# A change to a kernel

A Trainium2 kernel in raw Bass. Each change is traced through the code before it is run; then its result is given, and at the end why.

## The inputs

From the reference program:

~~~python
D_MODEL = 1024
BATCH = 1
SEQ = 256
DEPTH = 2
CHUNK = 64
N_META = 16
SB_HEADS = 8
SB_HEAD_DIM = 64
SB_WIDTH = SB_HEADS * SB_HEAD_DIM
CONV_CH = D_MODEL // 2
CONV_K = 31
D_FF = 2816
Q_BLOCK = 128
NORM_EPS = 1e-6
LN_EPS = 1e-5
IN_SIZES = [SB_WIDTH, SB_WIDTH, SB_WIDTH, CONV_CH, CONV_CH, D_MODEL, D_MODEL]
IN_SPLITS = [int(s) for s in np.cumsum(IN_SIZES)[:-1]]
IN_WIDTH = int(sum(IN_SIZES))
N_MIXERS = 4
RMS_EPS = 1e-6
D_FF_2 = ((8 * D_MODEL // 3 + 255) // 256) * 256
DA_HEAD_DIM = 64
DA_HEADS = D_MODEL // (2 * DA_HEAD_DIM)
DA_QBLOCK = 128
RT_HEADS = 4
RT_KEY_DIM = D_MODEL // RT_HEADS
RT_VAL_DIM = 2 * RT_KEY_DIM
RT_CHUNK = 128
SG_WIDTH = 3 * D_MODEL
SG_GROUPS = 8
SG_CHUNK = 128
LRU_WIDTH = ((4 * D_MODEL // 3 + 255) // 256) * 256
LRU_BLOCK = 128
LRU_BLOCKS = LRU_WIDTH // LRU_BLOCK
CONV_WIDTH = 4
RG_C = 8.0
_drawn_inputs = setup_inputs
def setup_inputs(seed=0):
    out = dict(first_inputs(seed))
    for name, value in second_inputs(seed + 1).items():
        if name != "x":
            out[name + "_2"] = value
    return out
def setup_inputs(seed=0):
    import zlib
    import numpy as np
    out = dict(_drawn_inputs(seed))
    spreads = {}
    factors = {'ffn1_norm_2': 3.791,
     'ffn2_norm_2': 5.923,
     'da_q_gain_2': 4.668,
     'da_k_gain_2': 5.247,
     'da_subln_2': 10.688,
     'rt_subln_2': 58.0}
    for name, (base, spread) in spreads.items():
        noise = np.random.default_rng([zlib.crc32(name.encode()), seed]).standard_normal(out[name].shape)
        drawn = base * np.exp(spread * noise) if base else spread * noise
        out[name] = __import__('jax').numpy.asarray(drawn.astype(out[name].dtype))
    for name, factor in factors.items():
        out[name] = (out[name] * factor).astype(out[name].dtype)
    return out
~~~

## The kernel

This version passes the check below. Parts that the changes do not touch are left out, as marked.

~~~python
import math
from contextlib import ExitStack
import numpy as np
import concourse.bass as bass
from concourse import mybir
D = 1024
KD = D // 128
META = 16
SEQ = 256
T = META + SEQ
FF = 2816
FT = FF // 128
HALF = FT // 2
K8 = KD * 128
K11 = HALF * 128
RING = 4
X_PARTS = 4
X_TILES = KD // X_PARTS
CONV_K = 31
CH = 4
SB_HEADS = 8
DA_HEADS = 8
# ... lines 23 to 27 left out
FINAL = PHASES.index("final")
LAST_MIX = FINAL - 2
STREAM = {
    "ffn": [(2 * FT, K8), (2 * KD, K11)],
    "mix": [(36, K8), (8, K8), (8, K8)],
    "da": [(24, K8), (8, K8)],
# ... lines 34 to 40 stand in the diff
        out.append(dict(P=p, P8=p8, P11=p11, A=a, F=f))
        for count, cols in STREAM[kind]:
            p += count
            if cols == K8:
                p8 += count
# ... lines 46 to 64 left out
PLACE = [*(t for c in CONV_ORDER for t in (12 + c, 16 + c)), *range(8, 12), *QK_PLACE, *range(28, 36), *range(20, 28)]
FIRST_PANELS = 16
IN_PANELS = 36
A_SLOT, B_SLOT, V_SLOT, Q_SLOT, K_SLOT, G_SLOT = 12, 16, 8, 0, 4, 20
# ... lines 69 to 71 left out
    both = [t for pair in zip(b, a[lead:]) for t in pair]
# ... lines 73 to 79 left out
MIX_BANKS = 3
V_BANKS = (6, 7, 5)
TAP_BANK = 3
FOUR_BANKS = 4 * RT_HEADS + 8
TAP_RING = 4
# ... lines 85 to 93 stand in the diff
    ALU = mybir.AluOpType
    ACT = mybir.ActivationFunctionType
    AX = mybir.AxisListType
    ctx = ExitStack()
    with ctx:
        def sb(name, shape, dt=f32, where=None):
            return (where or ctx).enter_context(nc.sbuf_tensor(name, shape, dt))
        def sem(name):
            return ctx.enter_context(nc.semaphore(name))
        raw = sb("raw", [128, RING, K11])
        whi = sb("whi", [128, RING, K11], f32r)
        wlo = sb("wlo", [128, RING, K11], f32r)
        h = sb("h", [128, KD, T])
        u_hi = sb("u_hi", [128, KD, T], f32r)
        u_lo = sb("u_lo", [128, KD, T], f32r)
        sq = sb("sq", [128, T])
        ssq = sb("ssq", [128, T])
        R = sb("R", [128, T])
        epsilons = sb("epsilons", [128, 3])
        rms_eps, ln_eps, one = (epsilons[:, i:i + 1] for i in range(3))
        consts = sb("consts", [128, CONSTS, 128])
        mean_d, mean_512, mean_128, mean_64, ident, ones_f, tri_f = (consts[:, i, :] for i in range(7))
# ... lines 116 to 160 left out
        with ExitStack() as area:
            dist = sb("dist", [128, 384], f32, area)
            dist_r = sb("dist_r", [128, 384], f32r, area)
            slope_r = sb("slope_r", [128, DA_HEADS, 128], f32r, area)
            dqk = sb("dqk", [128, 2, 2, SEQ], f32, area)
            dsq = sb("dsq", [128, 2, SEQ], f32, area)
            drq = sb("drq", [128, 2, SEQ], f32, area)
# ... lines 168 to 176 stand in the diff
            da_ = sb("da_", [128, 384], f32, area)
            dT_hi = sb("dT_hi", [128, 2, 384], f32r, area)
# ... lines 179 to 183 left out
            dy_hi = sb("dy_hi", [128, DA_HEADS, SEQ], f32r, area)
            dy_lo = sb("dy_lo", [128, DA_HEADS, SEQ], f32r, area)
# ... lines 186 to 206 left out
        bank = [ctx.enter_context(nc.psum_tensor(f"bank{i}", [128, 512], f32)) for i in range(6)]
# ... lines 208 to 210 left out
        raw_loaded = [sem(f"raw_loaded{i}") for i in range(RING)]
        hi_ready, lo_ready, panel_used = sem("hi_ready"), sem("lo_ready"), sem("panel_used")
        a_evac = sem("a_evac")
        h_done, u_hi_ready, u_ready = sem("h_done"), sem("u_hi_ready"), sem("u_ready")
# ... lines 215 to 232 left out
        m_hi_ready, m_ready, gate_done = (sem(s) for s in ("m_hi_ready", "m_ready", "gate_done"))
        r2_log, d_ro_log, d_rq_log, r_ro_log = (
            sem(s) for s in ("r2_log", "d_ro_log", "d_rq_log", "r_ro_log"))
        qk_hi_ready, qk_ready, vt_full, v_hi_ready, v_ready = (
            sem(s) for s in ("qk_hi_ready", "qk_ready", "vt_full", "v_hi_ready", "v_ready"))
        z_full, az_done, e_done, l_done, nlk_done = (
            sem(s) for s in ("z_full", "az_done", "e_done", "l_done", "nlk_done"))
        lk_hi_ready, lk_ready, c_full = (sem(s) for s in ("lk_hi_ready", "lk_ready", "c_full"))
        at_hi_ready, at_ready = (sem(s) for s in ("at_hi_ready", "at_ready"))
# ... lines 242 to 249 stand in the diff
            sem(s) for s in ("d_t_full", "d_T_hi", "d_T_ready", "d_av_full", "d_o_done", "d_osq"))
        d_osum, d_ro_done, d_on_done, d_y_hi, d_y_ready = (
            sem(s) for s in ("d_osum", "d_ro_done", "d_on_done", "d_y_hi", "d_y_ready"))
        r_vt_full, r_v_hi, r_v_ready, r_qk_hi, r_qk_ready, r_s_full = (
            sem(s) for s in ("r_vt_full", "r_v_hi", "r_v_ready", "r_qk_hi", "r_qk_ready", "r_s_full"))
        r_dec, r_at_done, r_at_hi, r_at_ready, r_av_full, r_o_done = (
            sem(s) for s in ("r_dec", "r_at_done", "r_at_hi", "r_at_ready", "r_av_full", "r_o_done"))
        r_osq, r_osum, r_ro_done, r_on_done = (sem(s) for s in ("r_osq", "r_osum", "r_ro_done", "r_on_done"))
# ... lines 258 to 265 left out
        def products(pe, out, slot, k, x_hi, x_lo, first, last):
            w_h, w_l = whi[:, slot, k * 128:k * 128 + 128], wlo[:, slot, k * 128:k * 128 + 128]
            pe.matmul(out, w_h, x_hi, start=first, stop=False)
            pe.matmul(out, w_h, x_lo, start=False, stop=False)
            return pe.matmul(out, w_l, x_hi, start=False, stop=last)
        def act_split(act, n, it=0):
            if not isinstance(it, int) or n < PANELS:
                act.wait_ge(raw_loaded[n % RING], 16 * (n // RING + 1) + 16 * it)
                if n >= RING:
                    act.wait_ge(panel_used, n - RING + 1 + RING * it)
                act.activation(whi[:, n % RING, 0:COLS[n]], raw[:, n % RING, 0:COLS[n]],
                               ACT.Copy).then_inc(hi_ready, 1)
        def dve_split(dve, n, it=0):
            if not isinstance(it, int) or n < PANELS:
                dve.wait_ge(hi_ready, n + 1 + RING * it)
                dve.tensor_tensor(wlo[:, n % RING, 0:COLS[n]], raw[:, n % RING, 0:COLS[n]],
                                  whi[:, n % RING, 0:COLS[n]], ALU.subtract).then_inc(lo_ready, 1)
# ... lines 283 to 309 left out
        def pool_update(pool, y):
# ... lines 311 to 317 left out
            for f in range(KD):
# ... lines 319 to 323 left out
                else:
                    pool.wait_ge(ssq_done, KD * n + f)
                    pool.tensor_tensor(sq[:, win(y)], h[:, f, win(y)], h[:, f, win(y)],
                                       ALU.mult).then_inc(sq_done, 1)
                    pool.wait_ge(sq_done, (KD - 1) * (n - 1) + f)
                    pool.tensor_tensor(ssq[:, win(y)], ssq[:, win(y)], sq[:, win(y)],
                                       ALU.add).then_inc(ssq_done, 1)
                    if y == FINAL:
                        pool.wait_ge(gsq_done, f + 1)
                        if f > 1:
                            pool.wait_ge(gssq_done, f - 1)
# ... lines 335 to 341 stand in the diff
            return 0 if t <= RT_HEADS else 1
        def panel_bank(j):
# ... lines 344 to 369 left out
        def act_rsqrt(act, out, src, eps, log_done, count, done):
            act.activation(out, src, ACT.Ln, bias=eps).then_inc(log_done, 1)
            act.wait_ge(log_done, count)
            act.activation(out, out, ACT.Exp, scale=-0.5).then_inc(done, 1)
# ... lines 374 to 409 left out
        def _(pe):
# ... lines 411 to 436 left out
            def out_proj(y, n0, per_tile, tiles, x, ready, count, N, lag=3):
                group = RING // per_tile
                with pe.Fori(0, KD // group) as it:
                    for j in range(group):
                        pe.wait_ge(h_done, KD * (y + 1) + j - 1 + group * it)
                        for q in range(per_tile):
                            n = n0 + per_tile * j + q
                            pe.wait_ge(lo_ready, n + 1 + RING * it)
                            for k in range(tiles):
                                K, last = q * tiles + k, per_tile * tiles - 1
                                if j == 0 and (K == 0 or K > last - lag):
                                    pe.wait_ge(ready, count - (lag if K == 0 else last - K))
                                mm = products(pe, bank[4 + j % 2][:, 0:N], n % RING, k, *x(K),
                                              K == 0, K == last)
                            mm.then_inc(panel_used, 1)
            def mix(y, l):
                b = BASE[y]
                P, A = b["P"], b["A"]
# ... lines 455 to 486 left out
                def transpose_v():
                    pe.wait_ge(const_loaded, CONST_LOADS * 16)
                    pe.wait_ge(a_evac, A + 12)
                    vf = proj[:, :, :].rearrange("p a t -> p (a t)")
                    for bk, s0 in zip(V_BANKS, KEY_AT):
                        for f in range(4):
                            at = (V_SLOT + f) * T + s0
                            mm = pe.transpose(bank[bk][:, f * 128:f * 128 + 128], vf[:, at:at + 128], ident)
                        mm.then_inc(vt_full, 1)
# ... lines 496 to 541 left out
                for part in range(2):
                    for p in range(4):
# ... lines 544 to 548 left out
                        for ff in range(2):
                            g = 36 + 8 * part + 2 * p + ff
                            pe.wait_ge(a_evac, A + g - MIX_BANKS + 1)
                            for k in range(4):
# ... lines 553 to 556 left out
                                mm = products(pe, bank[g % MIX_BANKS][:, 0:N2], n % RING, 4 * ff + k, x_hi,
# ... lines 558 to 561 left out
            def in_panel2(y, j, acc=None):
                b = BASE[y]
                acc = j if acc is None else acc
                pe.wait_ge(lo_ready, b["P"] + j + 1)
                pe.wait_ge(a_evac, b["A"] + acc - (1 if acc < FOUR_BANKS + 2 else 3))
                for k in range(KD):
                    if j == 0 and k in (0, KD - 2, KD - 1):
                        pe.wait_ge(u_ready, u_base(y) + (KD - 2 if k == 0 else k + 1))
                    mm = products(pe, bank[panel_bank(acc)][:, 0:SEQ], (b["P"] + j) % RING, k, u_hi[:, k, META:T],
                                  u_lo[:, k, META:T], k == 0, k == KD - 1)
                mm.then_inc(panel_used, 1)
            def da(y):
# ... lines 574 to 580 stand in the diff
                        if k0 == 0:
                            pe.wait_ge(lo_ready, n + 1)
                        for k in range(k0, k1):
                            first = f % 2 == 0 and k == 0
                            w_h, w_l = (w[:, n % RING, k * 128:k * 128 + 128] for w in (whi, wlo))
                            for i, (w, x) in enumerate(((w_h, dy_hi), (w_h, dy_lo), (w_l, dy_hi))):
                                mm = pe.matmul(bank[f // 2][:, SEQ * (f % 2):SEQ * (f % 2) + SEQ], w, x[:, k, :],
                                               start=(first and i == 0), stop=(k == KD - 1 and i == 2),
                                               skip_group_check=True)
                        if k1 == KD:
                            mm.then_inc(panel_used, 1)
# ... lines 592 to 594 left out
                              start=True, stop=True).then_inc(d_qksum, 1)
                def scores(hd):
# ... lines 597 to 602 stand in the diff
                        for n, (qq, kk) in enumerate(((dn_hi, dn_hi), (dn_hi, dn_lo), (dn_lo, dn_hi))):
                            for m in range(2):
                                rows = slice(64 * m, 64 * m + 64)
                                pe.matmul(bank[6 + m][:, c0:c0 + w],
                                          qq[rows, 0, 128 * i:128 * i + 128], kk[rows, 1, 0:w],
                                          start=(i == 0 and n == 0), stop=False, skip_group_check=True)
                    for m in range(2):
                        mm = pe.matmul(bank[6 + m][:, 0:384], slope_r[:, hd, :], dist_r[:, :],
                                       start=False, stop=True, skip_group_check=True)
                    mm.then_inc(d_s_full, 1)
                def transpose_a(hd):
                    pe.wait_ge(d_a_done, 2 * (hd + 1))
                    if hd >= 1:
                        pe.wait_ge(d_T_ready, hd)
# ... lines 617 to 703 stand in the diff
                def v_panel(hd, q):
                    n = b["P"] + 8 * hd + 4 + q
                    pe.wait_ge(lo_ready, n + 1)
                    if q == 0 and hd >= 1:
                        pe.wait_ge(r_v_ready, 2 * hd)
                    for kk in range(2):
                        k = 2 * q + kk
                        w_h, w_l = (w[:, n % RING, 512 * kk:512 * kk + 512] for w in (whi, wlo))
                        for i in range(2):
                            tok = slice(META + 128 * i, META + 128 * i + 128)
                            pe.matmul(bank[2 + i][:, :], u_hi[:, k, tok], w_h, start=(k == 0), stop=False)
                            pe.matmul(bank[2 + i][:, :], u_lo[:, k, tok], w_h, start=False, stop=False)
                            mm = pe.matmul(bank[2 + i][:, :], u_hi[:, k, tok], w_l, start=False, stop=(k == KD - 1))
# ... lines 717 to 719 left out
                for t in range(RT_HEADS + 2):
                    for c in range(8):
# ... lines 722 to 727 left out
                        if t == 0 and c == 1:
                            for i in range(2):
                                mm = pe.matmul(bank[6][:, 2 * i:2 * i + 2], ssq[:, META + 128 * i:META + 128 * i + 128],
# ... lines 731 to 784 left out
        def _(act):
# ... lines 786 to 793 left out
            act_split(act, 1)
            act_split(act, 2)
            for f in range(KD):
                act.activation(x_square(f), h[:, f, :], ACT.Square).then_inc(x_sq_done, 1)
                if f == 3:
                    act_split(act, 3)
# ... lines 800 to 809 stand in the diff
                    for q in range(per_tile):
                        act_split(act, n0 + per_tile * f + q + RING)
            def ffn(y):
                b, W = BASE[y], win(y)
# ... lines 814 to 841 left out
            def mix(y, l):
                b = BASE[y]
                P, A, H = b["P"], b["A"], SB_HEADS * l
# ... lines 845 to 861 left out
                def panel(j):
                    act_split(act, P + j + RING)
                    if 12 <= j < 20:
                        f = (j - 12) // 2
                        act.wait_ge(a_evac, A + j + 1)
                        act.activation(qk[:, f if j % 2 else 8 + f, :], proj[:, PLACE[j], :],
                                       ACT.Copy).then_inc(qk_hi_ready, 1)
# ... lines 869 to 888 left out
                for t in range(SB_HEADS + 3):
# ... lines 890 to 940 left out
                    if t == NORM_HEAD + 1:
                        for c in range(CH):
                            act.wait_ge(yn_done, CH * l + c + 1)
                            act.activation(proj[:, A_SLOT + c, W2], proj[:, A_SLOT + c, W2], ACT.Silu,
                                           scale=conv_w(l, c, CONV_K + 1), bias=conv_w(l, c, CONV_K + 2))\
# ... lines 946 to 962 left out
            def da(y):
                b = BASE[y]
                P, A = b["P"], b["A"]
                act_norm(act, y)
                def normed_hi(hd):
                    act.wait_ge(d_on_done, hd + 1)
                    act.activation(dy_hi[:, hd, :], don[:, hd % 2, :], ACT.Copy).then_inc(d_y_hi, 1)
# ... lines 970 to 978 stand in the diff
                              d_rq_log, hd + 1, d_rq_done)
                def weights_high(hd):
                    act.wait_ge(d_t_full, hd + 1)
                    act.activation(dT_hi[:, hd % 2, :], bank[5][:, 0:384], ACT.Copy).then_inc(d_T_hi, 1)
                def exps(hd):
                    act.wait_ge(d_nmax, 2 * (hd + 1))
                    for i, (c0, w) in enumerate(((0, 128), (128, 256))):
                        for m in range(2):
                            j = 2 * i + m
                            act.activation(dp[:, m, c0:c0 + w], bank[6 + m][:, c0:c0 + w], ACT.Exp,
                                           bias=dst[:, 4 + j:5 + j], accum_out=dst[:, 8 + j:9 + j])\
                               .then_inc(d_exps, 1)
                def qk_high(hd):
                    act.wait_ge(d_n_done, 2 * (hd + 1))
                    if hd >= 1:
# ... lines 994 to 1000 stand in the diff
                    act.wait_ge(d_o_done, hd + 1)
                    if hd >= 2:
                        act.wait_ge(d_osum, hd - 1)
                    act.activation(dosq[:, hd % 2, :], do_[:, hd % 2, :], ACT.Square).then_inc(d_osq, 1)
# ... lines 1005 to 1060 stand in the diff
                act_norm(act, y)
                def gated_hi(j):
                    act.wait_ge(r_p_done, j + 1)
                    act.activation(ry_hi[:, j, :], rp[:, j % 2, :], ACT.Copy).then_inc(r_y_hi, 1)
                for t in range(RT_HEADS + 2):
                    for c in range(8):
# ... lines 1067 to 1070 left out
                        if 1 <= t <= RT_HEADS and c == 0:
# ... lines 1072 to 1076 left out
                            act.activation(rdec[:, :], rdist[:, :], ACT.Exp,
                                           scale=math.log(1.0 - 2.0 ** (-5 - hd))).then_inc(r_dec, 1)
# ... lines 1079 to 1126 left out
        def _(dve):
# ... lines 1128 to 1138 left out
            dve.tensor_tensor(sl[:, :, :], sl[:, :, :], gt[:, :, :], ALU.add).then_inc(x_sum, 1)
            dve.wait_ge(x_sum, 3)
            dve.tensor_tensor(ssq[:, :], sl[:, 0, :], sl[:, 1, :], ALU.add).then_inc(ssq_done, KD)
# ... lines 1142 to 1148 stand in the diff
                    dve.wait_ge(panel_used, n0 + (f // 2 * 2 + 2 if sources and f < RING else per_tile * (f + 1)))
                    dve.scalar_tensor_tensor(out=h[:, f, W], in0=src, scalar=factor,
                                             in1=h[:, f, W], op0=ALU.mult, op1=ALU.add).then_inc(h_done, 1)
                    if per_tile == 1 and f > 0:
                        dve_update(dve, y + 1, f - 1)
# ... lines 1154 to 1160 stand in the diff
                W = win(y)
                dve.wait_ge(R_sq_ready, 1)
                dve.tensor_tensor(R_sq[:, W], R_sq[:, W], NORM[:, SEQ:2 * SEQ], ALU.mult).then_inc(R2_mean, 1)
                dve.wait_ge(R_ready, norm_count(y) + 1)
                dve.wait_ge(R2_ready, 1)
                dve.tensor_tensor(R[:, W], R2[:, W], R_sq[:, W], ALU.mult).then_inc(R_joined, 1)
                dve.wait_ge(lam_exp, 1)
                dve.scalar_tensor_tensor(out=lam2[:, 2:3], in0=lam2[:, 1:2], scalar=LAM_INIT, in1=lam2[:, 0:1],
                                         op0=ALU.subtract, op1=ALU.subtract).then_inc(lam_step, 1)
                dve.wait_ge(R_joined, 1)
            def ffn(y):
                b, N, W = BASE[y], width(y), win(y)
# ... lines 1173 to 1192 left out
                            tile(b["P"] + 2 * p, b["A"] + 2 * p, b["F"] + p, 2 * it + p, p, it, False)
# ... lines 1194 to 1200 left out
                        tile(b["P"] + 2 * p, b["A"] + 2 * p, b["F"] + p, p, p, 0, False, split=(p == 1))
                with dve.Fori(2 if y == FINAL + 1 else (1 if y == 0 else 0), FT // 2 - 1) as it:
                    for p in range(2):
                        tile(b["P"] + 2 * p, b["A"] + 2 * p, b["F"] + p, 2 * it + p, p, it, False)
                for p in range(2):
                    f = FT - 2 + p
                    tile(b["P"] + 2 * f, b["A"] + 2 * f, b["F"] + f, f, p, 0, True)
                out_proj(y, b["P"] + 2 * FT, 2, 0.5, N)
            def mix(y, l):
                b = BASE[y]
                P, A, H = b["P"], b["A"], SB_HEADS * l
# ... lines 1212 to 1214 left out
                def read_out(j):
                    dve.wait_ge(panel_used, P + j + 1)
                    cols = T if j < 20 else N2
                    src, dst = bank[j % MIX_BANKS][:, 0:cols], proj[:, PLACE[j], T - cols:T]
                    if 12 <= j < 20 and j % 2 == 0:
                        dve.scalar_tensor_tensor(out=dst, in0=src, scalar=64 ** -0.5, in1=R[:, :],
                                                 op0=ALU.mult, op1=ALU.mult).then_inc(a_evac, 1)
                    else:
                        dve.tensor_tensor(dst, src, R[:, T - cols:T], ALU.mult).then_inc(a_evac, 1)
                    dve_split(dve, P + j + RING)
# ... lines 1225 to 1250 left out
                def panel(j):
                    read_out(j)
                    if 13 <= j < 21:
                        qk_lo(j - 13)
# ... lines 1255 to 1326 left out
                for p in range(4):
# ... lines 1328 to 1338 left out
                    for f in (2 * p, 2 * p + 1):
                        dve.wait_ge(m_hi_ready, KD * l + f + 1)
                        dve.tensor_tensor(qk[:, KD + f, W2], proj[:, G_SLOT + f, W2], qk[:, f, W2],
                                          ALU.subtract).then_inc(m_ready, 1)
                dve_split(dve, P + 43 + RING)
                out_proj(y, P + 44, 1, 1.0, N2)
            def da(y):
                b = BASE[y]
# ... lines 1347 to 1374 stand in the diff
                    dve.tensor_reduce(dst[:, 6:8], pair67[:, :, 128:384], AX.X, ALU.max, negate=True).then_inc(d_nmax, 1)
                def qk_normed(hd):
                    dve.wait_ge(d_rq_done, hd + 1)
                    for i, g in enumerate((q_gain, k_gain)):
                        dve.scalar_tensor_tensor(out=dn[:, i, :], in0=dqk[:, hd % 2, i, :], scalar=g,
                                                 in1=drq[:, i, :], op0=ALU.mult,
                                                 op1=ALU.mult).then_inc(d_n_done, 1)
                def qk_low(hd):
                    dve.wait_ge(d_n_hi, hd + 1)
                    dve.tensor_tensor(dn_lo[:, :, :], dn[:, :, :], dn_hi[:, :, :], ALU.subtract).then_inc(d_n_ready, 1)
                def weights(hd):
# ... lines 1386 to 1396 left out
                    for i, (c0, w) in enumerate(((0, 128), (128, 256))):
                        dve.wait_ge(d_t1, 2 * hd + i + 1)
                        dve.scalar_tensor_tensor(out=da_[:, c0:c0 + w], in0=dp[:, 0, c0:c0 + w],
                                                 scalar=dst[:, 12 + 2 * i:13 + 2 * i], in1=dt1[:, c0:c0 + w],
                                                 op0=ALU.mult, op1=ALU.add).then_inc(d_a_done, 1)
                def weights_low(hd):
                    dve.wait_ge(d_T_hi, hd + 1)
                    dve.tensor_tensor(dT_lo[:, hd % 2, :], bank[5][:, 0:384], dT_hi[:, hd % 2, :], ALU.subtract)\
                       .then_inc(d_T_ready, 1)
                def out_copy(hd):
                    dve.wait_ge(d_av_full, hd + 1)
                    if hd >= 2:
                        dve.wait_ge(d_osq, hd - 1)
# ... lines 1410 to 1470 stand in the diff
                dve.wait_ge(R_ready, norm_count(y) + 1)
                def normed(f):
                    dve.scalar_tensor_tensor(out=ro[:, f, :], in0=ro[:, f, :], scalar=rt_gain(f), in1=rro[:, :],
                                             op0=ALU.mult, op1=ALU.mult).then_inc(r_on_done, 1)
                def gated(j):
                    dve.wait_ge(r_silu, j + 1)
                    dve.wait_ge(r_on_done, 4 * (j // 4 + 1))
                    dve.tensor_tensor(rp[:, j % 2, :], ro[:, j, :], rsg[:, j % 2, :], ALU.mult).then_inc(r_p_done, 1)
# ... lines 1479 to 1618 left out
CONSTS = 10
# ... lines 1620 to 1631 left out
def kernel(**inputs):
# ... lines 1633 to 1637 left out
    def panels(w, tiles):
        K, F = w.shape
# ... lines 1640 to 1644 left out
    p8, p11 = [], []
# ... lines 1646 to 1648 left out
    for l in range(2):
        feed_forward(x["ffn1_w_gate"][l], x["ffn1_w_up"][l], x["ffn1_w_down"][l])
        w = panels(x["w_in"][l], 8)
        p8.append(w[PLACE])
        p8.extend([pairs(x["w_conv_out"][l]), pairs(x["w_attn_out"][l]), panels(x["w_out"][l], 8)])
        feed_forward(x["ffn2_w_gate"][l], x["ffn2_w_up"][l], x["ffn2_w_down"][l])
    for l in range(2):
        w = x["ffn1_w_in_2"][l]
# ... lines 1657 to 1663 stand in the diff
            for hd in range(RT_HEADS):
                p8.append(w[[2 * hd, 2 * hd + 1, 8 + 2 * hd, 9 + 2 * hd]])
                v = x["rt_w_in_2"][0][:, 2048 + 512 * hd:2560 + 512 * hd]
                p8.append(v.reshape(4, 2, 128, 512).transpose(0, 2, 1, 3).reshape(4, 128, K8))
            p8.append(w[32:48])
# ... lines 1669 to 1696 left out
~~~

## The check

Each version is built for the chip and then run in the instruction-level simulator with its race detector on. The run must end, and the outputs must be finite and agree with the reference within bounds. A version can fail by a data race, a semaphore race, a deadlock, NaN or inf, wrong values, a read of memory that it has not written, or a refusal by the build. The simulator fills memory that was never written with NaN and refuses most reads of bytes that still belong to an earlier tile. The race detector takes semaphore waits and drains, with what follows from them, as order. Queue order serves between TensorE's matmuls and transposes, except in the row-tile case below; on another engine it does not order a compute instruction's write after an earlier compute instruction's read, whatever the distance. It also counts as data races, when nothing orders them, two engines on one PSUM bank and 32-partition quadrant, reads included; two matmuls from different row tiles of one tiling mode into one bank and quadrant; and two Pool instructions in which different Q7 cores both read or both write the same 16 partitions, the cores being counted from each operand's start partition. A wait on an engine's compute instruction covers its earlier compute instructions. Most reads of SBUF or PSUM bytes last written under another tensor's name are refused, padding included.

## Change 1, to the kernel above

~~~diff
--- before.py
+++ after.py
@@ -34,7 +34,7 @@
     "rt": [(48, K8), (16, K8)],
     "final": [],
 }
-ACCS = {"ffn": 2 * FT, "mix": 36 + 16, "da": 24, "rt": 32, "final": 0}
+ACCS = {"ffn": 2 * FT, "mix": 36 + 16, "da": 16, "rt": 32, "final": 0}
 def bases():
     out, p, p8, p11, a, f = [], 0, 0, 0, 0, 0
     for kind in PHASES:
@@ -85,9 +85,10 @@
 def head_panel(half):
     j = FIRST_PANELS + half
     return range(j, j + 1) if j < IN_PANELS else range(0)
-V_LAG = 3
+V_LAG = 2
+LAST_BANKS = (4, 5, 6, 2)
 DA_PANELS = [(part, t - (V_LAG if part == 2 else 0)) for t in range(DA_HEADS + V_LAG) for part in range(3)]
-DA_PANELS = [(part, hd) for part, hd in DA_PANELS if 0 <= hd < DA_HEADS]
+DA_PANELS = [(part, n) for part, n in DA_PANELS if 0 <= n < DA_HEADS]
 def build(nc, w8, w11, xT, small, cst, lam, outT):
     f32 = mybir.dt.float32
     f32r = mybir.dt.float32r
@@ -168,9 +169,11 @@
             dn = sb("dn", [128, 2, SEQ], f32, area)
             dn_hi = sb("dn_hi", [128, 2, SEQ], f32r, area)
             dn_lo = sb("dn_lo", [128, 2, SEQ], f32r, area)
-            dv = sb("dv", [128, SEQ], f32, area)
-            dv_hi = sb("dv_hi", [128, 2, SEQ], f32r, area)
-            dv_lo = sb("dv_lo", [128, 2, SEQ], f32r, area)
+            dR = sb("dR", [128, 4], f32, area)
+            dv_hi = sb("dv_hi", [128, 2, 512], f32r, area)
+            dv_lo = sb("dv_lo", [128, 2, 512], f32r, area)
+            dw_hi = sb("dw_hi", [128, K8], f32r, area)
+            dw_lo = sb("dw_lo", [128, K8], f32r, area)
             dp = sb("dp", [128, 2, 384], f32, area)
             dst = sb("dst", [128, 16], f32, area)
             dt1 = sb("dt1", [128, 384], f32, area)
@@ -242,8 +245,9 @@
         o_full, ao_hi_ready, ao_ready = (sem(s) for s in ("o_full", "ao_hi_ready", "ao_ready"))
         d_sq_done, d_qksum, d_rq_done, d_n_done, d_n_hi, d_n_ready = (
             sem(s) for s in ("d_sq_done", "d_qksum", "d_rq_done", "d_n_done", "d_n_hi", "d_n_ready"))
-        d_vt_full, d_v_hi, d_v_ready, d_s_full, d_bias_ready = (
-            sem(s) for s in ("d_vt_full", "d_v_hi", "d_v_ready", "d_s_full", "d_bias_ready"))
+        d_v_hi, d_v_ready, d_s_full, d_bias_ready = (
+            sem(s) for s in ("d_v_hi", "d_v_ready", "d_s_full", "d_bias_ready"))
+        d_R_full, d_R_log, d_R_ready = (sem(s) for s in ("d_R_full", "d_R_log", "d_R_ready"))
         d_nmax, d_exps, d_rec, d_c1, d_t1, d_a_done = (
             sem(s) for s in ("d_nmax", "d_exps", "d_rec", "d_c1", "d_t1", "d_a_done"))
         d_t_full, d_T_hi, d_T_ready, d_av_full, d_o_done, d_osq = (
@@ -335,7 +339,7 @@
                         pool.tensor_tensor(gssq[:, win(y)], (gsq[:, 0, :] if f == 1 else gssq)[:, win(y)],
                                            gsq[:, f % 2, win(y)], ALU.add).then_inc(gssq_done, 1)
         def out_sum(hd):
-            return bank[3][:, SEQ:2 * SEQ] if hd < 4 else bank[4][:, 0:SEQ]
+            return bank[3][:, SEQ:2 * SEQ] if hd < 4 else bank[4 if hd % 2 == 0 else 2][:, 0:SEQ]
         def rt_acc(t, c):
             return 4 * t + c if t < RT_HEADS else 4 * RT_HEADS + 8 * (t - RT_HEADS) + c
         def norm_step(t):
@@ -574,7 +578,7 @@
                 b = BASE[y]
                 def out_tiles(f0, f1, k0, k1):
                     if k0 == 0:
-                        pe.wait_ge(a_evac, b["A"] + (23 if f1 <= 2 else 24))
+                        pe.wait_ge(a_evac, b["A"] + 16)
                     pe.wait_ge(d_y_ready, k1)
                     for f in range(f0, f1):
                         n = b["P"] + 24 + f
@@ -597,6 +601,7 @@
                     pe.wait_ge(d_n_ready, hd + 1)
                     if hd == 0:
                         pe.wait_ge(d_bias_ready, DA_HEADS + 1)
+                        pe.wait_ge(d_R_log, 1)
                     else:
                         pe.wait_ge(d_exps, 4 * hd)
                     for i, (c0, w) in enumerate(((0, 128), (128, 256))):
@@ -617,87 +622,101 @@
                     for at in (0, 128, 256):
                         mm = pe.transpose(bank[5][:, at:at + 128], da_[:, at:at + 128], ident)
                     mm.then_inc(d_t_full, 1)
-                def transpose_v(hd):
-                    pe.wait_ge(a_evac, b["A"] + DA_PANELS.index((2, hd)) + 1)
-                    if hd >= 1:
-                        pe.wait_ge(d_v_ready, hd)
-                    for i in range(2):
-                        mm = pe.transpose(bank[2][:, 128 * i:128 * i + 128],
-                                          dv[:, 128 * i:128 * i + 128], ident)
-                    mm.then_inc(d_vt_full, 1)
+                def v_panel(p):
+                    n = b["P"] + DA_PANELS.index((2, p))
+                    pe.wait_ge(lo_ready, n + 1)
+                    if p % 2 == 0 and p >= 2:
+                        pe.wait_ge(d_v_ready, p)
+                    for kk in range(4):
+                        k = 4 * (p % 2) + kk
+                        w_h, w_l = (w[:, n % RING, 256 * kk:256 * kk + 256] for w in (whi, wlo))
+                        for i in range(2):
+                            tok = slice(META + 128 * i, META + 128 * i + 128)
+                            out = bank[2][:, 256 * i:256 * i + 256]
+                            pe.matmul(out, u_hi[:, k, tok], w_h, start=(k == 0 and i == 0), stop=False,
+                                      skip_group_check=True)
+                            pe.matmul(out, u_lo[:, k, tok], w_h, start=False, stop=False, skip_group_check=True)
+                            mm = pe.matmul(out, u_hi[:, k, tok], w_l, start=False, stop=(k == KD - 1),
+                                           skip_group_check=True)
+                    mm.then_inc(panel_used, 1)
                 def weighted_values(hd):
                     pe.wait_ge(d_T_ready, hd + 1)
-                    pe.wait_ge(d_v_ready, hd + 1)
+                    pe.wait_ge(d_v_ready, 2 * (hd // 2 + 1))
                     if hd >= 1:
                         pe.wait_ge(d_o_done, hd)
                     if 1 <= hd < 5:
-                        pe.wait_ge(d_ro_done, hd)
+                        pe.wait_ge(d_ro_log, hd)
                     for i, (c0, t0) in enumerate(((0, 0), (256, 128))):
                         for n, (vv, aa) in enumerate(((dv_hi, dT_hi), (dv_hi, dT_lo), (dv_lo, dT_hi))):
-                            mm = pe.matmul(bank[3][:, t0:SEQ], vv[:, hd % 2, 128 * i:128 * i + 128],
+                            at = 256 * i + 128 * (hd % 2)
+                            mm = pe.matmul(bank[3][:, t0:SEQ], vv[:, hd // 2 % 2, at:at + 128],
                                            aa[:, hd % 2, c0:c0 + SEQ - t0], start=(i == 0 and n == 0),
                                            stop=(i == 1 and n == 2), skip_group_check=True)
                     mm.then_inc(d_av_full, 1)
                 def out_sums(hd):
                     pe.wait_ge(d_osq, hd + 1)
-                    if hd >= 5:
-                        pe.wait_ge(d_ro_done, hd)
+                    if hd == 5:
+                        pe.wait_ge(d_v_ready, DA_HEADS)
+                    if hd >= 6:
+                        pe.wait_ge(d_ro_log, hd - 1)
                     pe.matmul(out_sum(hd), mean_128, dosq[:, hd % 2, :], start=True,
                               stop=True, skip_group_check=True).then_inc(d_osum, 1)
                 for t in range(DA_HEADS):
-                    in_panel2(y, DA_PANELS.index((0, t)))
+                    in_panel2(y, DA_PANELS.index((0, t)), 2 * t)
                     if t == 0:
                         pe_norm(pe, y)
                     if t >= 2:
                         scores(t - 2)
+                    if t >= 5:
+                        out_sums(t - 5)
                     if t >= 3:
                         transpose_a(t - 3)
-                    if t >= 4:
-                        transpose_v(t - 4)
                     if t >= 1:
                         qk_sums(t - 1)
-                    in_panel2(y, DA_PANELS.index((1, t)))
+                    in_panel2(y, DA_PANELS.index((1, t)), 2 * t + 1)
+                    if t == 0:
+                        for i in range(2):
+                            mm = pe.matmul(bank[6][:, 2 * i:2 * i + 2], ssq[:, META + 128 * i:META + 128 * i + 128],
+                                           mean_d[:, 0:2], start=True, stop=True, skip_group_check=True)
+                        mm.then_inc(d_R_full, 1)
                     if t >= 4:
                         weighted_values(t - 4)
                     if t >= V_LAG:
-                        in_panel2(y, DA_PANELS.index((2, t - V_LAG)))
-                    if t >= 4:
-                        out_sums(t - 4)
-                in_panel2(y, DA_PANELS.index((2, 5)))
-                transpose_v(4)
+                        v_panel(t - V_LAG)
+                v_panel(6)
+                scores(6)
+                out_sums(3)
+                transpose_a(5)
                 qk_sums(7)
-                scores(6)
-                transpose_a(5)
-                in_panel2(y, DA_PANELS.index((2, 6)))
+                v_panel(7)
                 weighted_values(4)
-                transpose_v(5)
-                in_panel2(y, DA_PANELS.index((2, 7)))
-                transpose_v(6)
+                out_tiles(0, 2, 0, 3)
+                scores(7)
                 out_sums(4)
+                transpose_a(6)
                 weighted_values(5)
-                scores(7)
-                transpose_a(6)
-                out_tiles(0, 2, 0, 3)
+                out_tiles(2, RING, 0, 3)
                 out_sums(5)
-                transpose_v(7)
                 weighted_values(6)
-                out_tiles(2, RING, 0, 3)
-                out_sums(6)
                 transpose_a(7)
                 out_tiles(0, RING, 3, 4)
+                out_sums(6)
                 weighted_values(7)
                 out_tiles(0, RING, 4, 5)
                 out_sums(7)
-                out_tiles(0, RING, 5, 7)
-                out_tiles(0, RING, DA_HEADS - 1, DA_HEADS)
+                out_tiles(0, RING, 5, 6)
+                out_tiles(0, RING, 6, 7)
+                out_tiles(0, RING, 7, 8)
                 for f in range(RING, KD):
                     n = b["P"] + 24 + f
                     pe.wait_ge(lo_ready, n + 1)
-                    if f >= RING + 2:
-                        pe.wait_ge(h_done, KD * (y + 1) + f - 1)
                     for k in range(KD):
-                        mm = products(pe, bank[4 + f % 2][:, 0:SEQ], n % RING, k, dy_hi[:, k, :], dy_lo[:, k, :],
-                                      k == 0, k == KD - 1)
+                        w_h, w_l = (w[:, k * 128:k * 128 + 128] if f == RING else ring[:, n % RING, k * 128:k * 128 + 128]
+                                    for w, ring in ((dw_hi, whi), (dw_lo, wlo)))
+                        out = bank[LAST_BANKS[f - RING]][:, 0:SEQ]
+                        pe.matmul(out, w_h, dy_hi[:, k, :], start=(k == 0), stop=False)
+                        pe.matmul(out, w_h, dy_lo[:, k, :], start=False, stop=False)
+                        mm = pe.matmul(out, w_l, dy_hi[:, k, :], start=False, stop=(k == KD - 1))
                     mm.then_inc(panel_used, 1)
             def rt(y):
                 b = BASE[y]
@@ -800,10 +819,11 @@
             act_split(act, RING)
             act_split(act, RING + 1)
             act.wait_ge(eps_set, 3)
-            def out_proj(y, n0, per_tile):
+            def out_proj(y, n0, per_tile, split_ahead=0):
                 for f in range(KD):
                     if per_tile == 1 and f < KD - 1:
-                        act_split(act, n0 + f + RING)
+                        if f >= split_ahead:
+                            act_split(act, n0 + f + RING)
                         act_update(act, y + 1, f)
                         continue
                     act_update(act, y + 1, f)
@@ -970,9 +990,11 @@
                 def out_factor(hd):
                     act.wait_ge(d_osum, hd + 1)
                     act_rsqrt(act, dro[:, hd % 2, :], out_sum(hd), rms_eps, d_ro_log, hd + 1, d_ro_done)
-                def v_high(hd):
-                    act.wait_ge(d_vt_full, hd + 1)
-                    act.activation(dv_hi[:, hd % 2, :], bank[2][:, 0:SEQ], ACT.Copy).then_inc(d_v_hi, 1)
+                def v_high(g):
+                    act.wait_ge(panel_used, P + DA_PANELS.index((2, 2 * g + 1)) + 1)
+                    for i in range(2):
+                        act.activation(dv_hi[:, g % 2, 256 * i:256 * i + 256], bank[2][:, 256 * i:256 * i + 256], ACT.Copy,
+                                       scale=dR[:, 2 * i:2 * i + 1]).then_inc(d_v_hi, 1)
                 def qk_factor(hd):
                     act.wait_ge(d_qksum, hd + 1)
                     act_rsqrt(act, drq[:, :, :].rearrange("p a t -> p (a t)"), bank[4][:, :], rms_eps,
@@ -994,7 +1016,7 @@
                         act.wait_ge(d_s_full, hd)
                     act.activation(dn_hi[:, :, :], dn[:, :, :], ACT.Copy).then_inc(d_n_hi, 1)
                 def qk_squares(hd):
-                    act.wait_ge(a_evac, A + DA_PANELS.index((1, hd)) + 1)
+                    act.wait_ge(a_evac, A + 2 * hd + 2)
                     for i in range(2):
                         act.activation(dsq[:, i, :], dqk[:, hd % 2, i, :], ACT.Square).then_inc(d_sq_done, 1)
                 def out_squares(hd):
@@ -1005,56 +1027,60 @@
                 def split(part, hd):
                     act_split(act, P + DA_PANELS.index((part, hd)) + RING)
                 for t in range(DA_HEADS):
+                    if t == 4:
+                        act.wait_ge(d_R_ready, 1)
+                    if t >= 4 and t % 2 == 0:
+                        v_high(t // 2 - 2)
+                    split(0, t)
+                    if t == 1:
+                        act.wait_ge(d_R_full, 1)
+                        act_rsqrt(act, dR[:, :], bank[6][:, 0:4], rms_eps, d_R_log, 1, d_R_ready)
                     if t >= 5:
                         out_factor(t - 5)
-                    split(0, t)
-                    if t >= 4:
-                        v_high(t - 4)
+                    if t >= 2:
+                        exps(t - 2)
+                    if t >= 3:
+                        weights_high(t - 3)
                     if t >= 1:
                         qk_factor(t - 1)
-                    if t >= 3:
-                        weights_high(t - 3)
+                    split(1, t)
+                    qk_squares(t)
+                    if t >= 1:
+                        qk_high(t - 1)
+                    if t >= 4:
+                        out_squares(t - 4)
                     if t >= 5:
                         normed_hi(t - 5)
-                    if t >= 2:
-                        exps(t - 2)
-                    if t >= 1:
-                        qk_high(t - 1)
-                    split(1, t)
-                    if t >= 4:
-                        out_squares(t - 4)
-                    qk_squares(t)
                     if t >= V_LAG:
                         split(2, t - V_LAG)
+                v_high(2)
+                split(2, 6)
                 out_factor(3)
-                split(2, 5)
-                v_high(4)
+                exps(6)
                 qk_factor(7)
                 weights_high(5)
+                qk_high(7)
+                split(2, 7)
                 normed_hi(3)
-                exps(6)
-                qk_high(7)
-                split(2, 6)
+                v_high(3)
                 out_squares(4)
-                v_high(5)
-                split(2, 7)
-                v_high(6)
+                act.wait_ge(raw_loaded[(P + 28) % RING], 16 * ((P + 28) // RING + 1))
+                act.activation(dw_hi[:, :], raw[:, (P + 28) % RING, 0:K8], ACT.Copy).then_inc(hi_ready, 1)
+                exps(7)
+                weights_high(6)
+                out_squares(5)
                 out_factor(4)
-                out_squares(5)
-                weights_high(6)
+                weights_high(7)
                 normed_hi(4)
-                exps(7)
+                out_squares(6)
                 out_factor(5)
-                v_high(7)
-                out_squares(6)
+                out_factor(6)
                 normed_hi(5)
-                out_factor(6)
-                weights_high(7)
+                out_squares(7)
                 normed_hi(6)
-                out_squares(7)
                 out_factor(7)
-                normed_hi(DA_HEADS - 1)
-                out_proj(y, P + 24, 1)
+                normed_hi(7)
+                out_proj(y, P + 24, 1, split_ahead=1)
             def rt(y):
                 b = BASE[y]
                 P, A = b["P"], b["A"]
@@ -1142,7 +1168,7 @@
             dve_split(dve, RING)
             dve.tensor_tensor(both_gains[:, :], gain[:, FINAL, :], gain[:, FINAL + 1, :], ALU.mult).then_inc(gains_joined, 1)
             dve_split(dve, RING + 1)
-            def out_proj(y, n0, per_tile, factor, N, sources=None):
+            def out_proj(y, n0, per_tile, factor, N, sources=None, split_ahead=0):
                 W = win(y if N == width(y) else y + 1)
                 for f in range(KD):
                     src = sources[f] if sources else bank[4 + f % 2][:, 0:N]
@@ -1154,7 +1180,8 @@
                     if f == KD - 1:
                         dve_update(dve, y + 1, f)
                     for q in range(per_tile):
-                        dve_split(dve, n0 + per_tile * f + q + RING)
+                        if f >= split_ahead:
+                            dve_split(dve, n0 + per_tile * f + q + RING)
                         if per_tile == 2 and q == 0 and f < KD - 1:
                             dve_update(dve, y + 1, f)
             def final_factor(y):
@@ -1347,28 +1374,28 @@
                 P, A, W = b["P"], b["A"], win(y)
                 dve.wait_ge(lam_step, 5)
                 dve.wait_ge(R_ready, norm_count(y) + 1)
-                def read_out(j, dst):
-                    dve.wait_ge(panel_used, P + j + 1)
-                    dve.tensor_tensor(dst, bank[j % 2][:, 0:SEQ], R[:, W], ALU.mult).then_inc(a_evac, 1)
-                    dve_split(dve, P + j + RING)
+                def evac(part, hd):
+                    dve.wait_ge(panel_used, P + DA_PANELS.index((part, hd)) + 1)
+                    dve.tensor_tensor(dqk[:, hd % 2, part, :], bank[part][:, 0:SEQ], R[:, W], ALU.mult).then_inc(a_evac, 1)
+                def split(part, hd):
+                    dve_split(dve, P + DA_PANELS.index((part, hd)) + RING)
                 def normed_lo(hd):
                     dve.wait_ge(d_y_hi, hd + 1)
                     dve.tensor_tensor(dy_lo[:, hd, :], don[:, hd % 2, :], dy_hi[:, hd, :],
                                       ALU.subtract).then_inc(d_y_ready, 1)
-                def panel(part, hd):
-                    if part == 2 and hd >= 1:
-                        dve.wait_ge(d_vt_full, hd)
-                    read_out(DA_PANELS.index((part, hd)), dv[:, :] if part == 2 else dqk[:, hd % 2, part, :])
                 def normed(hd):
                     dve.wait_ge(d_ro_done, hd + 1)
                     if hd >= 2:
                         dve.wait_ge(d_y_ready, hd - 1)
                     dve.scalar_tensor_tensor(out=don[:, hd % 2, :], in0=do_[:, hd % 2, :], scalar=sub_gain, in1=dro[:, hd % 2, :],
                                              op0=ALU.mult, op1=ALU.mult).then_inc(d_on_done, 1)
-                def v_low(hd):
-                    dve.wait_ge(d_v_hi, hd + 1)
-                    dve.tensor_tensor(dv_lo[:, hd % 2, :], bank[2][:, 0:SEQ], dv_hi[:, hd % 2, :],
-                                      ALU.subtract).then_inc(d_v_ready, 1)
+                def v_low(g):
+                    for i in range(2):
+                        dve.wait_ge(d_v_hi, 2 * g + i + 1)
+                        dve.scalar_tensor_tensor(out=dv_lo[:, g % 2, 256 * i:256 * i + 256],
+                                                 in0=bank[2][:, 256 * i:256 * i + 256], scalar=dR[:, 2 * i:2 * i + 1],
+                                                 in1=dv_hi[:, g % 2, 256 * i:256 * i + 256], op0=ALU.mult,
+                                                 op1=ALU.subtract).then_inc(d_v_ready, 1)
                 def row_max(hd):
                     dve.wait_ge(d_s_full, hd + 1)
                     dve.tensor_reduce(dst[:, 4:6], pair67[:, :, 0:128], AX.X, ALU.max, negate=True).then_inc(d_nmax, 1)
@@ -1410,61 +1437,62 @@
                         dve.wait_ge(d_on_done, hd - 1)
                     dve.tensor_copy(do_[:, hd % 2, :], bank[3][:, 0:SEQ]).then_inc(d_o_done, 1)
                 for t in range(DA_HEADS):
-                    panel(0, t)
-                    if t >= 4:
-                        v_low(t - 4)
+                    if t >= 4 and t % 2 == 0:
+                        v_low(t // 2 - 2)
+                    evac(0, t)
                     if t >= 2:
                         row_max(t - 2)
+                    split(0, t)
                     if t >= 5:
                         normed(t - 5)
+                    if t >= 2:
+                        weights(t - 2)
+                    if t >= 3:
+                        weights_low(t - 3)
+                    evac(1, t)
                     if t >= 1:
                         qk_normed(t - 1)
-                    panel(1, t)
-                    if t >= 3:
-                        weights_low(t - 3)
                     if t >= 4:
                         out_copy(t - 4)
+                    split(1, t)
                     if t >= 1:
                         qk_low(t - 1)
                     if t >= 5:
                         normed_lo(t - 5)
-                    if t >= 2:
-                        weights(t - 2)
                     if t >= V_LAG:
-                        panel(2, t - V_LAG)
+                        split(2, t - V_LAG)
+                v_low(2)
+                row_max(6)
+                split(2, 6)
                 normed(3)
-                panel(2, 5)
-                v_low(4)
+                weights(6)
                 qk_normed(7)
-                row_max(6)
                 weights_low(5)
+                out_copy(4)
+                qk_low(7)
+                split(2, 7)
+                row_max(7)
+                v_low(3)
                 normed_lo(3)
-                qk_low(7)
-                panel(2, 6)
-                out_copy(4)
-                weights(6)
-                v_low(5)
-                panel(2, 7)
-                v_low(6)
                 out_copy(5)
+                weights_low(6)
+                weights(7)
                 normed(4)
-                row_max(7)
-                weights_low(6)
+                weights_low(7)
+                out_copy(6)
                 normed_lo(4)
-                weights(7)
-                v_low(7)
+                dve.wait_ge(hi_ready, P + 29)
+                dve.tensor_tensor(dw_lo[:, :], raw[:, (P + 28) % RING, 0:K8], dw_hi[:, :], ALU.subtract).then_inc(lo_ready, 1)
                 normed(5)
-                out_copy(6)
+                out_copy(7)
+                normed(6)
                 normed_lo(5)
-                normed(6)
-                weights_low(7)
                 normed_lo(6)
-                out_copy(7)
                 normed(7)
-                normed_lo(DA_HEADS - 1)
+                normed_lo(7)
                 out_proj(y, P + 24, 1, 1.0, SEQ,
                          [bank[f // 2][:, SEQ * (f % 2):SEQ * (f % 2) + SEQ] if f < RING
-                          else bank[4 + f % 2][:, 0:SEQ] for f in range(KD)])
+                          else bank[LAST_BANKS[f - RING]][:, 0:SEQ] for f in range(KD)], split_ahead=1)
             def rt(y):
                 b = BASE[y]
                 P, A, W = b["P"], b["A"], win(y)
@@ -1657,7 +1685,8 @@
         feed_forward(w[:, :FF], w[:, FF:], x["ffn1_w_out_2"][l])
         if l == 0:
             w = panels(x["da_w_in_2"][0], 8)
-            p8.append(w[[part * DA_HEADS + hd for part, hd in DA_PANELS]])
+            v = x["da_w_in_2"][0][:, 2048:].reshape(2, 4, 128, 4, 256).transpose(3, 0, 2, 1, 4).reshape(8, 128, K8)
+            p8.append(_np.stack([v[n] if part == 2 else w[part * DA_HEADS + n] for part, n in DA_PANELS]))
             p8.append(panels(x["da_w_out_2"][0], 8))
         else:
             w = panels(x["rt_w_in_2"][0], 8)
~~~

### Trace

1. Hunks in order.
   - ACCS["da"] goes 24→16. V_LAG goes 3→2. LAST_BANKS (4,5,6,2) is new.
   - `dv` goes. `dR` and `dw_hi/lo` come, and `dv_hi/lo` widen to [128,2,512].
   - Semaphore `d_vt_full` goes; `d_R_full/log/ready` come.
   - `out_sum` uses bank 4 or 2 for hd≥4.
   - PE: out_tiles waits `a_evac` +16; scores waits `d_R_log`; `v_panel` replaces `transpose_v`; several waits move to `d_ro_log`; the loop and tail are reordered; the last four output tiles use LAST_BANKS.
   - ACT: split_ahead, new `v_high`, reordered loop, `dw_hi` split.
   - DVE: evac/split are separated, new `v_low`, reordered loop, `dw_lo`.
   - Host: V panels are repacked in 256-column groups.

2. Panel order. With V_LAG=2, DA_PANELS has (0,0),(1,0) at indices 0 and 1, (2,0) at 6, (2,5) at 21, (2,6) at 22 and (2,7) at 23. PE issues v_panel(t-2) after panel (1,t), then panels 6 and 7, so `panel_used` counts agree. Q and K accumulators are 2t and 2t+1. The wait `a_evac` A+acc-1 frees the bank from two accumulators back, and 16 evacuations match ACCS.

3. V layout. The host's reshape(2,4,128,4,256).transpose(3,0,2,1,4) gives panel 2g+half, with k=4*half+kk in columns 256*kk. `v_panel` reads exactly that. Bank 2 takes tokens on partitions and 256 columns per token half. Only k==0, i==0 has start. Per the Trainium skill on PSUM, that clears the bits of the whole bank, so the first write of i=1 overwrites. The values agree with the slice `256 * i + 128 * (hd % 2)`.

4. `dR`. PE multiplies ssq tokens by mean_d into bank 6 columns 0..3, and all four columns are read by Ln. scores(0), the next printed bank 6 writer, waits `d_R_log` 1. v_high waits `d_R_ready` at t=4. DVE gets dR through `d_v_hi`, a later ACT instruction. Nothing in dR is read unwritten.

5. Do v_high and v_low collide in bank 2? ACT's `v_high(g)` issues two activations on `bank[2][:, 256 * i:256 * i + 256]`, i=0 then i=1, each with `.then_inc(d_v_hi, 1)`. DVE's `v_low(g)` waits inside its loop: `dve.wait_ge(d_v_hi, 2 * g + i + 1)`.
   - For g=0, i=0 the wait is for 1. ACT's first activation satisfies it.
   - DVE then reads bank 2 columns 0..255 on all 128 partitions. ACT's second activation is reading bank 2 columns 256..511 on the same partitions.
   - Columns 0..511 of fp32 are one 2 KiB bank. The Trainium skill on PSUM states that ScalarE and VectorE reads of one bank and quadrant collide even on disjoint columns, and the check counts reads.

6. Could another line order that pair? ACT waits on nothing between i=0 and i=1. DVE's v_low(0) at t=4 opens the iteration; its previous waits concern t=3 work, while v_high(0) opens ACT's t=4. No DVE wait covers the second activation before the DVE read of i=0, and no wait puts that read ahead of the activation. The pair is unordered for g=0, and likewise for g=1, 2, 3. The removed code had one activation and one subtract per head with a single wait, so it lacked this overlap. The suspicion stands.

7. Slot reuse of `dv_hi`. v_high(2) rewrites slot 0 after panel (2,5) at t=7; weighted_values(1) ran on PE at t=5. v_high(3) follows v_panel(7), after weighted_values(3). v_panel(2) waits `d_v_ready` 2, both v_low halves. These are ordered.

8. `out_sum` banks. out_sums(4) writes bank 4 after `d_osq` 5, which follows ACT's qk_factor(7). out_sums(5) waits `d_v_ready` 8 for bank 2. out_sums(6) waits `d_ro_log` 5 and out_sums(7) waits 6: exactly the previous readers of banks 4 and 2. weighted_values(hd) needs only the Ln read of bank 3, so `d_ro_log` hd suffices.

9. weights(t-2) now precedes weights_low(t-3). Is `da_` still read by transpose_a(t-3) then? The earlier DVE waits at t (panel (0,t), scores, out_sums) all precede that transpose on PE. Part of `weights` is left out, so a wait on `d_t_full` may stand there; this remains undecided.

10. Tail progress. PE's wv(4) needs `d_v_ready` 6 from v_low(2). weights_low(5) needs qk_factor(7), which needs qk_sums(7), already unblocked by squares at t=7. row_max(7) needs qk_low(7). wv(7) needs weights_low(7), fed by transpose_a(7). normed(7) needs out_sums(7), after `d_y_ready` 5. No cycle was found.

11. Panel P+28 goes to `dw_hi/lo` with one `hi_ready` and one `lo_ready` increment, after P+27 and before P+29; split_ahead=1 skips its ordinary split. PE f=4 waits lo_ready P+29. Banks 4, 5, 6, 2 were last read before `d_y_ready` 8, which PE awaits, so dropping the `h_done` wait leaves no reuse.

12. The new SBUF adds about 11 KiB in the da area; the total cannot be formed. v_low has one PSUM input and a [128,1] scalar, which is legal.

13. Weighing: the arithmetic and the waits elsewhere hold on the printed lines. The bank 2 overlap between ACT's second half and DVE's first half is unordered on every schedule and is met at t=4. The `da_` question is only possible. The forecast is a PSUM bank conflict reported as a data race.

Verdict before the run: it fails with a data race (chance of passing: 4 in 100).

### Result

The version failed with a data race.

~~~text
PsumBankConflict: PSUM bank conflict (core 0): DVE READ(bank2) and the earlier Activation READ(bank2) both use PSUM bank 2, partitions 0-31, and nothing orders them: the earlier instruction is Activation instruction #1092 and engine DVE is only synchronized with Activation instructions through #1091.
Prior Instruction I-12261 : ACT Activation out=[dt.float32r@dv_hi_set+256:[[1024, 128], [1, 256]]] in=[dt.float32@bank2_set+256:[[512, 128], [1, 256]], 0, dt.float32@dR_set+2:[[4, 128], [1, 1]], 0] func=ActivationFunctionType.Copy  update:S[d_v_hi]++1
Current Instruction I-15463 : DVE TensorScalarPtr wait:S[d_v_hi]>=1 out=[dt.float32r@dv_lo_set:[[1024, 128], [1, 256]]] in=[dt.float32@bank2_set:[[512, 128], [1, 256]], dt.float32@dR_set:[[4, 128], [1, 1]], dt.float32r@dv_hi_set:[[1024, 128], [1, 256]]] op0=AluOpType.mult reverse0=False op1=AluOpType.subtract reverse1=False apply_transpose=False is_tensor_scalar_addr=False is_scalar_tensor_tensor=True is_tensor_tensor_scan=False negate_second_output=False  update:S[d_v_ready]++1
~~~

## Trying a fix

Steps 5 and 6 found this fault. DVE I-15463 reads `bank2` from column 0 after `S[d_v_hi]>=1`, while Activation I-12261, instruction #1092, reads it from column 256; DVE is synchronized only through #1091. `v_low(g)` must await `2 * g + 2` before either read.

~~~diff
--- before.py
+++ after.py
@@ -1391,6 +1391,6 @@
                                              op0=ALU.mult, op1=ALU.mult).then_inc(d_on_done, 1)
                 def v_low(g):
+                    dve.wait_ge(d_v_hi, 2 * g + 2)
                     for i in range(2):
-                        dve.wait_ge(d_v_hi, 2 * g + i + 1)
                         dve.scalar_tensor_tensor(out=dv_lo[:, g % 2, 256 * i:256 * i + 256],
                                                  in0=bank[2][:, 256 * i:256 * i + 256], scalar=dR[:, 2 * i:2 * i + 1],
~~~

Both ACT reads of a group now precede both DVE reads, and the next `v_high` still follows `v_panel`, which awaits `d_v_ready`. ACT needs nothing from `v_low` between its two halves, so no cycle arises; counts and space stay the same. The `da_` order of step 9 was already exercised by `weights(1)` before the message. The remaining risk is the unrun tail with banks 2 and 4, whose printed waits appear to close, and left-out lines. Chance of passing: 87 in 100.

The patched version passed the check.

The pass confirms that waiting for both activations removes the conflict, and that the tail runs through with correct values in the simulator; the patched version was not run on a chip. It cures the fault and keeps the whole change. It gives up the overlap of DVE's first half with ACT's second, which is the conflict itself.

## Why change 1 failed

The deciding rule, from the check and the Trainium skill's PSUM page, is that two engines may not use one bank and 32-partition quadrant unordered, reads and disjoint columns included. Before the change, `v_low(hd)` waited for the single `d_v_hi` increment of its head, and the next `transpose_v` waited for `d_v_ready` before `v_high` could read bank 2 again. A chip would be at risk too: the page reports overlapping ScalarE and VectorE reads raising `PSUM_COLLISION`, mostly with wrong data.

The trace in hindsight. Steps 5 and 6 decided it, and both hold.

The indices 6, 21, 22 and 23, the final `d_v_ready` of 8, and the SBUF growth (4096 + 8192 - 1024 + 16 = 11280 bytes, about 11 KiB) hold.

Step 9 left the reuse of `da_` open because part of `weights` is left out. The patched version keeps that order and meets no race, so the check finds it ordered; a wait in the left-out lines is likely. Its pass also settles, for the simulator, the progress argued in step 10. The space left open in step 12 was settled by the first run already, since that version was built and ran as far as the message.

To carry over. When one PSUM evacuation becomes several pieces split between ScalarE and VectorE, check that each access of one engine to that bank and quadrant is ordered, in either direction, with each access of the other. A wait that covers only the piece whose data the second engine needs leaves the first engine's later pieces unordered with it, unless something else orders them.
